# A change to a kernel

A Trainium2 kernel in raw Bass. Each change is traced through the code before it is run; then its result is given, and at the end why.

## The inputs

From the reference program:

~~~python
D_MODEL = 1024
BATCH = 1
SEQ = 512
DEPTH = 1
N_BRANCH = 4
MIX = D_MODEL // 4
ML_HEADS = 4
ML_DH = MIX // ML_HEADS
ML_CHUNK = 64
GLA_HEADS = 4
GLA_DH = MIX // GLA_HEADS
GLA_RANK = 16
GLA_TAU = 16.0
GLA_CHUNK = 16
CONF_WIDTH = 31
SC_WIDTH = 3
FFN_WIDTH = 3
FFN_HIDDEN = ((8 * D_MODEL // 3 + 255) // 256) * 256
EPS = 1e-6
IN_SPLITS = (
    ("ml_q", MIX), ("ml_k", MIX), ("ml_v", MIX), ("ml_o", MIX),
    ("ml_i", ML_HEADS), ("ml_f", ML_HEADS),
    ("gla_q", MIX), ("gla_k", MIX), ("gla_v", MIX), ("gla_r", MIX), ("gla_a", GLA_RANK),
    ("conf", 2 * MIX),
    ("sc", 3 * MIX),
    ("gate", N_BRANCH * D_MODEL),
)
IN_WIDTH = sum(w for _, w in IN_SPLITS)
POOL_WIDTH = D_MODEL // 2
POOL_GROUPS = 4
POOL_GROUP_DIM = POOL_WIDTH // POOL_GROUPS
POOL_WINDOWS = (2, 4, 8, 16)
N_HEADS = 8
HEAD_DIM = 64
ATTN_WIDTH = N_HEADS * HEAD_DIM
ROT_DIM = HEAD_DIM // 4
ROPE_THETA = 500000.0
IDX_HEADS = 8
IDX_DIM = 64
TOPK_MAX = 256
Q_BLOCK = 128
def setup_inputs(seed=0):
    out = dict(first_inputs(seed))
    for name, value in second_inputs(seed + 1).items():
        if name != "x":
            out[name + "_2"] = value
    return out
def setup_inputs(seed=0):
    import zlib
    import numpy as np
    out = dict(_drawn_inputs(seed))
    spreads = {}
    factors = {'tm_post_g': 3.066,
     'cm_post_g': 3.112,
     'ml_i_bias': 64.0,
     'ml_norm_g': 7.443,
     'gla_a_bias': 6.866,
     'gla_norm_g': 6.089,
     'conf_dw_b': 8.0,
     'conf_ln_g': 6.412,
     'conf_ln_b': 34.152,
     'conf_out_b': 25.09,
     'merge_gate_b': 8.0,
     'conv_b_2': 4.422,
     'norm_mix_g_2': 2.955,
     'norm_ffn_g_2': 3.384}
    for name, (base, spread) in spreads.items():
        noise = np.random.default_rng([zlib.crc32(name.encode()), seed]).standard_normal(out[name].shape)
        drawn = base * np.exp(spread * noise) if base else spread * noise
        out[name] = __import__('jax').numpy.asarray(drawn.astype(out[name].dtype))
    for name, factor in factors.items():
        out[name] = (out[name] * factor).astype(out[name].dtype)
    return out
~~~

## The kernel

This version passes the check below. Parts that the changes do not touch are left out, as marked.

~~~python
import numpy as np
import concourse.bass as bass
from concourse import mybir
from contextlib import ExitStack
FP32 = mybir.dt.float32
F32R = mybir.dt.float32r
U32 = mybir.dt.uint32
ALU = mybir.AluOpType
ACT = mybir.ActivationFunctionType
AX = mybir.AxisListType
P = 128
D = 1024
S = 512
KT = D // P
# ... lines 15 to 37 left out
VECTORS = [
# ... lines 39 to 47 left out
for _g, _group in enumerate(VECTORS):
# ... lines 49 to 98 left out
        self.bank, self.n, self.full = bank, n, None
# ... lines 100 to 121 left out
ORDER = {0: tuple(range(8)), 1: tuple(range(8)), 2: (7, 0, 1, 2, 3, 4, 5, 6), 3: tuple(range(8))}
def program(nc, A, out):
    ctx = ExitStack()
    with ctx:
        def sb(name, shape, dt=FP32):
            return ctx.enter_context(nc.sbuf_tensor(name, shape, dt))
        sems = {}
        def sem(name):
            if name not in sems:
                sems[name] = ctx.enter_context(nc.semaphore(name))
            return sems[name]
        raw = [sb(f"w_raw{i}", [P, UNIT]) for i in range(2)]
        w_hi = [sb(f"w_hi{i}", [P, UNIT], F32R) for i in range(2)]
        w_lo = [sb(f"w_lo{i}", [P, UNIT], F32R) for i in range(2)]
        x = sb("x", [P, KT, S])
        h_hi = sb("h_hi", [P, KT, S], F32R)
        h_lo = sb("h_lo", [P, KT, S], F32R)
        y_hi = sb("y_hi", [P, 4, S], F32R)
        y_lo = sb("y_lo", [P, 4, S], F32R)
        cst = sb("cst", [P, N_CONST])
        par = sb("par", [P, len(VECTORS) * P])
        mod = sb("mod", [P, 48])
        gain = sb("gain", [P, 5, KT])
        sq = sb("sq", [P, 2, S])
        rstd = sb("rstd", [P, S])
        tbuf = sb("tbuf", [P, 2, S])
        small = sb("small", [P, 256])
        bias_if = sb("bias_if", [MH, 2])
        gl_low = sb("gl_low", [GC, S + MIX])
        WORK = 17936
        work = sb("work", [P, WORK])
        bank = [ctx.enter_context(nc.psum_tensor(f"bank{b}", [P, 512], FP32)) for b in range(8)]
        def area(at, *shape):
            n = int(np.prod(shape))
            assert at + n <= WORK, (at, n)
            v = work[:, at:at + n]
            if len(shape) == 2:
                v = v.rearrange("p (a b) -> p a b", a=shape[0])
            if len(shape) == 3:
                v = v.rearrange("p (a b c) -> p a b c", a=shape[0], b=shape[1])
            return v
        def const(name):
            at, n = CONST_AT[name]
            return cst[:, at:at + n]
        def col(name, i=0, n=1):
            at = COLUMN[name]
            return par[:, at + i:at + i + n]
        ident = const("ident")
        x_tok, rows_in = area(0, TT, D), area(4096, len(VECTORS), P)
        ada_first = [area(4864 + UNIT * k, KT, 2 * P) for k in range(6)]
        gates, merged = area(0, KT, S), area(KT * S, KT, S)
        sc_z, sc_c, sc_acc = area(0, MT, 2 + S), area(1040, MT, S), area(2080, MT, S)
        cf_u, cf_s, cf_acc = area(4096, MT, 30 + S), area(5184, MT, S), area(6208, MT, S)
        R = 2 * KT * S
        ada_later = [area(R + UNIT * k, KT, 2 * P) for k in range(4)]
        def ada_place(n):
            return ada_first[n % 6] if n < 8 else ada_later[(n + 2) % 4]
# ... lines 179 to 186 stand in the diff
                base, _, tap = name.partition("/")
                a = A[base]
                if tap:
                    src = a[0, int(tap), :].rearrange("(t p) -> t p", p=P)
                elif len(a.shape) == 3:
                    src = a[0].rearrange("k (t p) -> (k t) p", p=P)
                else:
                    src = a[0].rearrange("(t p) -> t p", p=P)
                eng.dma_start(rows_in[r:r + n, g, :], src).then_inc(sem(f"vec_in{g}"), 16)
                r += n
        ADA_LOADED = {(0, 0): (8, 9), (0, 1): (10, 11), (0, 2): (12, 13), (0, 4): (14, 15),
                      (1, 0): (16, 17), (1, 1): (18, 19), (1, 2): (20, 21), (1, 3): (22, 23)}
        ADA_TURNED = {(0, 2): (8, 9), (0, 3): (10, 11), (0, 4): (12, 13),
                      (1, 1): (14, 15), (1, 2): (16, 17), (1, 3): (18, 19), (1, 4): (20, 21)}
        ml_q, ml_k, ml_o = area(R, MT, S), area(R + 1024, MT, S), area(R + 2048, MT, S)
        ml_v = area(R + 3072, TT, MH * (HD + 1))
        ml_p, ml_h, ml_nm = area(R + 4112, 2, TT, S), area(R + 8208, TT, MIX), area(R + 9232, S)
        ml_rows = area(R + 4112, 6, S)
        gl_q, gl_k, gl_r, gl_v = area(R, MT, S), area(R + 1024, MT, S), area(R + 2048, MT, S), area(R + 3072, TT, MIX)
        gl_bs, gl_e, gl_kd = area(R + 4096, MT, S), area(R + 5120, 2, S), area(R + 6144, MT, S)
        gl_u, gl_ab = area(R + 4096, HD, NC), area(R + 6144, HD, NC)
        gl_sq, gl_at, gl_o = area(R + 8192, S), area(R + 8704, TT, P), area(R + 9216, S)
        gl_a = small[:, 128:128 + MT * NC]
        gl_kdt = sq
        hid, cbuf, ybuf = area(0, FT, S), area(FT * S, 2, 2, S), area(FT * S + 4 * S, KT, S)
        pool_t, pooled = area(0, 3, 16 + S), area(1584, POOL_G, S)
        iq, ik = area(4096, 4, S), area(6144, S)
        at_q, at_k, at_v = area(R, 4, S), area(R + 2048, 4, S), area(R + 4096, TT, S)
        masks = [area(R + 6144 + P * (qt * (qt + 1) // 2), (qt + 1) * P) for qt in range(TT)]
        at_s, at_pt, pool_w = area(R + 7424, 2, S), area(R + 8448, 2, S), area(R + 7424, POOL_G, P)
        o_tok, gain_final = area(0, TT, D), area(FT * S + 4 * S, D)
        c_act, ml_gt, ml_mt, ml_d, ml_ms = small[:, 0:8], small[:, 48:64], small[:, 64:80], small[:, 96:100], small[:, 100:116]
        one = small[:, 249:250]
        iw_t, at_m, at_sum = small[:, 16:48], small[:, 192:208], small[:, 208:224]
        fin_s, eps = small[:, 224:236], small[:, 255:256]
        loaded = [sem("w_loaded0"), sem("w_loaded1")]
        hi_done = sem("w_hi_done")
        parted = [sem("w_parted0"), sem("w_parted1")]
        w_used = sem("w_used")
        full = [sem(f"bank_full{b}") for b in range(8)]
        read = [sem(f"bank_read{b}") for b in range(8)]
        def wait_full(eng, t, i=0):
            s, n, step = t.full
            eng.wait_ge(s, n + i * step)
        def wait_read(eng, t, i=0):
            eng.wait_ge(read[t.bank], t.n + i)
        def wait_free(pe, t, i=0):
            if t.n > 1:
                pe.wait_ge(read[t.bank], t.n - 1 + i)
        def done(ins, t):
            ins.then_inc(t.full[0], 1)
        def release(ins, t):
            ins.then_inc(read[t.bank], 1)
        class Chain:
            def __init__(self, eng, name):
                self.eng, self.sem, self.n = eng, sem(name), 0
            def tick(self, ins):
# ... lines 244 to 269 left out
        tiles, T = Tiles(), {}
# ... lines 271 to 275 left out
        take("xT", AUX, KT)
        take("ss0", HOLD)
        take("vec", AUX, len(VECTORS) - 1)
# ... lines 279 to 361 left out
        def _(sp):
# ... lines 363 to 395 left out
            for n in range(8):
                if n == 6:
                    for g in range(1, len(VECTORS)):
# ... lines 399 to 435 left out
        def _(pool):
# ... lines 437 to 442 left out
            wait_full(pool, T["xT"][KT - 1])
# ... lines 444 to 468 left out
            def hidden(n):
                pool.nop().then_inc(sem("hid" + n), 1)
# ... lines 471 to 477 left out
            pool.wait_ge(sem("x_ready"), 3 * KT)
# ... lines 479 to 490 left out
                if n >= 8 and n % 2 == 0:
                    lo(U["iq"] + (n - 8) // 2 + 1)
                wait_full(pool, T["rope"][n])
                pool.tensor_tensor(tbuf[:, n % 2, :], tbuf[:, n % 2, :], const("rope_cos"), ALU.mult).then_inc(sem("rope_kept"), 1)
            for u in range(U["ikw"] + 2, U["up2"] + 1):
                lo(u)
            pool.wait_ge(sem("x_ready"), 4 * KT)
            pool.dma_start(gain_final, A["norm_final_g_2"].partition_broadcast(P)).then_inc(sem("gain_in"), 16)
            hidden("2")
        @block.scalar
        def _(act):
            ch = Chain(act, "act_step")
            vector_load(act, 0)
            for tt in range(TT):
                act.dma_start(x_tok[:, tt, :], A["x"][0, tt * P:(tt + 1) * P, :]).then_inc(sem("x_in"), 16)
            def split(u, i=0, units=0):
                act.wait_ge(loaded[u % 2], loaded_at(u) + (i * 16 if units else 0))
                if u >= 2:
                    act.wait_ge(w_used, u - 1 + i)
                act.activation(w_hi[u % 2][:, :], raw[u % 2][:, :], ACT.Copy).then_inc(hi_done, 1)
            sqn = [0]
            def square(src):
                n = sqn[0]
                if n >= 2:
                    act.wait_ge(sem("sq_used"), n - 1)
                sqn[0] += 1
                return act.activation(sq[:, n % 2, :], src, ACT.Square)
            def squares(k):
                for c in range(KT):
                    act.wait_ge(sem("x_ready"), KT * k + c + 1)
                    c = ORDER[k][c]
                    square(x[:, c, :]).then_inc(sem("sq_ready"), 1)
            def rsqrt(t, src=None):
                wait_full(act, t)
                ch.link(act.activation(rstd[:, :], bank[t.bank][:, :], ACT.Ln, bias=eps))
                act.activation(rstd[:, :], rstd[:, :], ACT.Exp, scale=-0.5).then_inc(read[t.bank], 1)
            hn = [0]
            def norm_hi(shift=None):
                for c in range(KT):
                    hn[0] += 1
                    act.wait_ge(sem("h_t"), hn[0])
                    b = 0.0 if shift is None else mod[:, shift + c:shift + c + 1]
                    act.activation(h_hi[:, c, :], tbuf[:, c % 2, :], ACT.Identity, bias=b).then_inc(sem("h_hi"), 1)
            def y_split(src, k, n):
                act.wait_ge(sem("y_src"), n)
                act.activation(y_hi[:, k, :], src, ACT.Copy).then_inc(sem("y_hi"), 1)
            def out_of(t, dst, func, **kw):
                wait_full(act, t)
                src = bank[t.bank][:, :]
                if len(dst.shape) == 3:
                    src = src[:, 0:dst.shape[1] * dst.shape[2]].rearrange("p (a b) -> p a b", a=dst.shape[1])
                release(act.activation(dst, src, func, **kw), t)
            def gate_step(name, c, bias, u, used):
                split(u + 1)
                for k in range(2):
                    cc = 2 * c + k
                    if used is not None:
                        wait_read(act, T[used][cc])
# ... lines 549 to 555 stand in the diff
            norm_hi(0)
            u = U["sc"]
            split(u + 1)
            for c in range(2):
                out_of(T["sc"][c], sc_c[:, c, :], ACT.Copy)
            for k in (2, 3, 4):
                split(u + k)
            for c in range(2):
                out_of(T["conf"][c], cf_s[:, c, :], ACT.Sigmoid)
            split(IFA)
            split(U["ml"])
            for k in range(2):
                y_split(sc_acc[:, k, :], k, k + 1)
            t = T["ifa"][0]
            wait_full(act, t)
            act.wait_ge(sem("bias_in"), 48)
            act.activation(gl_low[:, 0:S], bank[t.bank][64:64 + GC, :], ACT.Copy)
            act.activation(ml_rows[0:MH, 0, :], bank[t.bank][0:MH, :], ACT.Identity, bias=bias_if[:, 0:1])
            ch.link(act.activation(ml_rows[0:MH, 1, :], bank[t.bank][32:32 + MH, :], ACT.Identity, bias=bias_if[:, 1:2]))
            ch.link(act.activation(ml_rows[0:MH, 2, :], ml_rows[0:MH, 1, :], ACT.Abs))
            ch.link(act.activation(ml_rows[0:MH, 2, :], ml_rows[0:MH, 2, :], ACT.Exp, scale=-1.0))
            release(act.activation(ml_rows[0:MH, 2, :], ml_rows[0:MH, 2, :], ACT.Ln, bias=1.0), t)
            u = U["ml"]
            for k, (dst, func, scale) in enumerate(((ml_q, ACT.Copy, LOWER), (ml_k, ACT.Copy, 1.0), (None, None, None),
                                                    (ml_o, ACT.Sigmoid, 1.0))):
                split(u + k + 1)
                if dst is not None:
                    for c in range(2):
                        out_of(T["ml"][2 * k + c], dst[:, c, :], func, scale=scale)
            for c in range(2):
                act.wait_ge(sem("cf_centered"), c + 1)
                act.activation(cf_s[:, c, :], cf_acc[:, c, :], ACT.Square).then_inc(sem("cf_sq"), 1)
            def raw_gate(name, cc, bias=None):
                out_of(T[name][cc], gates[:, cc, :], ACT.Identity, **({} if bias is None else {"bias": col("merge_gate_b", bias + cc)}))
            def open_gates(name):
                for cc in range(KT):
                    wait_read(act, T[name][cc])
                    act.activation(gates[:, cc, :], gates[:, cc, :], ACT.Sigmoid).then_inc(sem(f"{name}_open"), 1)
            act.wait_ge(sem("ml_cols"), 1)
            act.activation(ml_mt, ml_mt, ACT.Exp, scale=-1.0).then_inc(sem("ml_floor"), 1)
            for n in range(MH * TT):
                h, j = divmod(n, TT)
                N = S - j * P
                if n == CF_VAR_AT + 1:
                    rsqrt(T["cf_var"][0])
                wait_full(act, T["ml_d"][n])
                if n >= 2:
                    wait_read(act, T["ml_qk"][n - 2])
                release(act.activation(tbuf[:, n % 2, 0:N], bank[T["ml_d"][n].bank][:, 0:N], ACT.Exp,
                                       bias=ml_gt[:, j * MH + h:j * MH + h + 1]), T["ml_d"][n])
                if GATE3_AFTER.get(n, 1) % 2 == 0:
                    split(U["gate3"] + GATE3_AFTER[n] // 2 + 1)
                if n - 2 in GATE3_AFTER:
                    raw_gate("gate3", GATE3_AFTER[n - 2], 3 * KT)
            split(U["gate3"] + 4)
            act.wait_ge(sem("ml_ms"), 1)
            ch.link(act.activation(ml_ms, ml_ms, ACT.Ln, scale=1.0 / HD, bias=eps))
            act.activation(ml_ms, ml_ms, ACT.Exp, scale=-0.5).then_inc(sem("ml_rs"), 1)
# ... lines 614 to 616 left out
            for c in range(2):
                act.wait_ge(sem("cf_scaled"), c + 1)
                ch.link(act.activation(cf_acc[:, c, :], cf_acc[:, c, :], ACT.Silu, bias=col("conf_ln_b", c)))
                act.activation(y_hi[:, 2 + c, :], cf_acc[:, c, :], ACT.Copy).then_inc(sem("y_hi"), 1)
# ... lines 621 to 634 left out
            for c in range(2):
                out_of(T["gla"][c], gl_q[:, c, :], ACT.Copy, scale=LOWER)
            TAU = 1.0 / 16.0
            for c in range(MT):
# ... lines 639 to 641 left out
                if c:
                    for k in range(2):
                        out_of(T["gla"][2 + k], gl_k[:, k, :], ACT.Copy)
# ... lines 645 to 659 left out
            def gla_squares(c):
# ... lines 661 to 665 left out
                act.activation(gl_o, bank[t.bank][:, :], ACT.Copy)
# ... lines 667 to 691 left out
            def merged_hi(n):
                for c in range(KT):
                    act.wait_ge(sem("added"), KT * n + c + 1)
                    act.activation(h_hi[:, c, :], merged[:, c, :], ACT.Copy).then_inc(sem("h_hi"), 1)
            def keep_and_square(name, order):
                for c in order:
                    t = T[name][c]
                    wait_full(act, t)
                    act.activation(ybuf[:, c, :], bank[t.bank][:, :], ACT.Copy)
                    n = sqn[0]
                    act.wait_ge(sem("sq_used"), n - 1)
                    act.activation(sq[:, n % 2, :], bank[t.bank][:, :], ACT.Square).then_inc(read[t.bank], 1)
# ... lines 704 to 709 left out
            squares(1)
            rsqrt(T["ss2"][0])
            norm_hi(3 * KT)
            def ffn(n, taps, bias):
# ... lines 714 to 729 left out
                def part_hi(d, i=0, at=None):
# ... lines 731 to 734 left out
                    act.activation(y_hi[:, k:k + 2, :].rearrange("p a b -> p (a b)"), work[:, bass.ds(i * (2 * S) + d * 2 * S, 2 * S)],
                                   ACT.Copy).then_inc(sem("down_hi" + n), 1)
# ... lines 737 to 750 left out
            squares(2)
# ... lines 752 to 754 left out
            act.wait_ge(sem("x_ready"), 3 * KT)
            for g in range(POOL_G):
# ... lines 757 to 760 left out
                out_of(T["pool"][g], pool_t[:, 0, 16:16 + S], ACT.Copy)
# ... lines 762 to 772 left out
            for name, scale in (("q", LOWER), ("k", 1.0)):
                for c in range(4):
# ... lines 775 to 777 left out
                    out_of(T[name][c], tbuf[:, k, :], ACT.Copy, scale=scale)
            for c in range(2):
                split(U["v"] + c + 1)
            for c in range(4):
# ... lines 782 to 784 left out
                out_of(T["iq"][c], tbuf[:, k, :], ACT.Copy)
# ... lines 786 to 789 left out
            act.activation(rstd[0:NH2, :], bank[t.bank][HD:HD + NH2, :], ACT.Copy, scale=float(NH2) ** -0.5)
            act.activation(tbuf[0:HD, k, :], bank[t.bank][0:HD, :], ACT.Copy)
            release(act.activation(tbuf[HD:P, k, :], bank[t.bank][0:HD, :], ACT.Copy), t)
# ... lines 793 to 815 left out
                act.activation(at_s[:, n % 2, 0:N], at_s[:, n % 2, 0:N], ACT.Exp, bias=at_m[:, n % 16:n % 16 + 1],
                               accum_out=at_sum[:, n % 16:n % 16 + 1]).then_inc(sem("at_exp"), 1)
            def at_turned(n):
                N, t = (n // NH2 + 1) * P, T["pt"][n]
                wait_full(act, t)
                if n >= 2:
                    act.wait_ge(sem("at_pv"), n - 1)
                release(act.activation(at_pt[:, n % 2, 0:N], bank[t.bank][:, 0:N], ACT.Copy), t)
            for n in range(HEADS + 4):
                if n < HEADS:
                    at_exponentials(n)
                if 1 <= n <= HEADS:
                    at_turned(n - 1)
                if n and ga_step(n - 1) is not None:
                    cc = ga_step(n - 1)
                    wait_read(act, T["yp"][cc])
                    raw_gate("ga", cc)
                if ga_step(n) is not None and ga_step(n) % 2 == 0:
                    split(U["ga"] + ga_step(n) // 2 + 1)
                if out_step(n) is not None:
                    qt = out_step(n)
                    t = T["oT"][qt]
                    wait_full(act, t)
                    act.activation(y_hi[:, :, qt * P:(qt + 1) * P], bank[t.bank][:, :].rearrange("p (a b) -> p a b", a=4), ACT.Copy)\
                        .then_inc(sem("y_hi"), 1)
            split(U["ya"] + 1)
            open_gates("ga")
            split(U["ya"] + 2)
            merged_hi(3)
            for c in range(4):
                split(U["wo2"] + c + 1)
            squares(3)
            rsqrt(T["ss5"][0])
            norm_hi()
            ffn("2", ("conv_w_2/0", "conv_w_2/1", "conv_w_2/2"), "conv_b_2")
            for n in range(2 * TT):
                t = T["fin"][n]
                wait_full(act, t)
                act.activation(h_hi[:, n, :], bank[t.bank][:, :], ACT.Square, accum_out=fin_s[:, n:n + 1]).then_inc(sem("fin_sq"), 1)
            act.wait_ge(sem("fin_sum"), 1)
            r = fin_s[:, 2 * TT:3 * TT]
            ch.link(act.activation(r, r, ACT.Ln, scale=1.0 / D, bias=eps))
            act.activation(r, r, ACT.Exp, scale=-0.5).then_inc(sem("fin_rstd"), 1)
        @block.tensor
        def _(pe):
            def weights_ready(u, i=0):
                pe.wait_ge(parted[u % 2], u // 2 + 1 + i)
            def three(dst, u, at, n, hi, lo, first, last):
                s = u % 2
                pe.matmul(dst, w_hi[s][:, at:at + n], hi, start=first, stop=False)
                pe.matmul(dst, w_hi[s][:, at:at + n], lo, start=False, stop=False)
                return pe.matmul(dst, w_lo[s][:, at:at + n], hi, start=False, stop=last)
            def three_v(dst, u, at, n, hi, lo, first, last):
                s = u % 2
                pe.matmul(dst, hi, w_hi[s][:, at:at + n], start=first, stop=False)
                pe.matmul(dst, lo, w_hi[s][:, at:at + n], start=False, stop=False)
                return pe.matmul(dst, hi, w_lo[s][:, at:at + n], start=False, stop=last)
# ... lines 873 to 879 stand in the diff
                else:
                    pe.wait_ge(sem("ada_summed"), summed(n))
                for k in range(2):
                    at = 2 * (n - first) + k
                    for r in range(KT if alone else 1):
                        mm = pe.matmul(bank[t.bank][:, at:at + 1], ada_place(n)[:, r, k * P:(k + 1) * P],
                                       c_act[:, r:r + 1] if alone else one, start=r == 0, stop=r == KT - 1 or not alone)
                mm.then_inc(sem("ada_turned"), 1)
            hseen = [0]
            def column_unit(u, tl, kt=KT, hi=h_hi, lo=h_lo, i=0, j=0, rows=P, fresh=False, at=0):
                weights_ready(u, j)
                C = UNIT // kt
                for n, t in enumerate(tl):
                    wait_free(pe, t, j)
                    for k in range(kt):
                        if fresh and n == 0:
                            pe.wait_ge(sem("h_ready"), hseen[0] + k + 1)
                        mm = three(bank[t.bank][0:rows, :], u, k * C + (at + n) * P, rows, hi[:, k, :], lo[:, k, :], k == 0, k == kt - 1)
                    done(mm, t)
                if fresh:
                    hseen[0] += kt
            def column_tile(name, n):
                column_unit(U[name] + n // 2, [T[name][n]], at=n % 2)
            def token_unit(u, tl):
                weights_ready(u)
                for n, t in enumerate(tl):
                    wait_free(pe, t)
                    for m in range(2):
                        for k in range(KT):
                            tok = slice((2 * n + m) * P, (2 * n + m + 1) * P)
                            mm = three_v(bank[t.bank][:, m * 256:(m + 1) * 256], u, k * 256, 256, h_hi[:, k, tok], h_lo[:, k, tok],
                                         k == 0, k == KT - 1)
                    done(mm, t)
            def turn(t, parts):
                wait_free(pe, t)
                for at, src in parts:
                    r, n = src.shape[0], src.shape[1]
                    mm = pe.transpose(bank[t.bank][0:n, at:at + r], src, ident[0:r, 0:r])
                done(mm, t)
            sn = [0]
            def mean_square(t, banks=None, cs=range(KT)):
                if cs[0] == 0:
                    wait_free(pe, t)
                for c in cs:
                    n = sn[0]
                    if banks is None:
                        mean_square.direct += 1
                        pe.wait_ge(sem("sq_ready"), mean_square.direct)
                    else:
                        wait_read(pe, banks[c])
                    mm = pe.matmul(bank[t.bank][:, :], const("ones_d"), sq[:, n % 2, :], start=c == 0, stop=c == KT - 1)
                    mm.then_inc(sem("sq_used"), 1)
                    sn[0] += 1
            mean_square.direct = 0
            pe.wait_ge(sem("consts_in"), 16)
            def turn_vectors(g):
                pe.wait_ge(sem(f"vec_in{g}"), 16 * len(VECTORS[g]))
                turn(T["vec"][g], [(0, rows_in[0:sum(n for _, n in VECTORS[g]), g, :])])
            turn_vectors(0)
# ... lines 939 to 945 stand in the diff
            for n in range(8):
                ada_columns(T["ada0"][0], n, 0)
            u = U["sc"]
            for k in range(3):
                column_unit(u + k, T["sc"][2 * k:2 * k + 2], fresh=k == 0)
            for k in range(2):
                column_unit(U["conf"] + k, T["conf"][2 * k:2 * k + 2])
            column_unit(IFA, T["ifa"])
            for k in range(3):
                (token_unit if k == 2 else column_unit)(U["ml"] + k, T["ml"][2 * k:2 * k + 2])
            def conformer_mean(t, src, there):
                wait_free(pe, t)
                for c in range(MT):
                    pe.wait_ge(there, c + 1)
                    mm = pe.matmul(bank[t.bank][:, :], const("ones_mix"), src[:, c, :], start=c == 0, stop=c == MT - 1)
                done(mm, t)
            pe.wait_ge(sem("ml_gates"), 1)
            turn(T["ml_cols"][0], [(r * 16 + j * MH, ml_rows[0:MH, 4 + r, j * P:(j + 1) * P]) for r in range(2) for j in range(TT)])
            column_unit(U["ml"] + 3, T["ml"][6:8])
            conformer_mean(T["cf_mu"][0], cf_acc, sem("cf_conv"))
            def ml_scores(h, j):
                n = h * TT + j
                t, N, lo = T["ml_d"][n], S - j * P, (h % 2) * HD
                wait_free(pe, t)
                pe.matmul(bank[t.bank][:, 0:N], const("sel")[0:MH, h * P:(h + 1) * P], ml_nm[0:MH, j * P:S], start=True, stop=False)
                done(pe.matmul(bank[t.bank][:, 0:P], ident, const("causal_st"), start=False, stop=True), t)
                t = T["ml_qk"][n]
                wait_free(pe, t)
                done(pe.matmul(bank[t.bank][:, 0:N], ml_k[lo:lo + HD, h // 2, j * P:(j + 1) * P], ml_q[lo:lo + HD, h // 2, j * P:S],
                               start=True, stop=True), t)
            def ml_values(h):
                t = T["ml_n"][h]
                wait_free(pe, t)
                for i in range(TT):
                    wait_read(pe, T["ml_qk"][h * TT + i])
                    for j in range(i + 1):
                        mm = pe.matmul(bank[t.bank][:, i * (HD + 1):(i + 1) * (HD + 1)], ml_p[:, h % 2, j, i * P:(i + 1) * P],
                                       ml_v[:, j, h * (HD + 1):(h + 1) * (HD + 1)], start=j == 0, stop=j == i)
                done(mm, t)
            for c in range(2):
                wait_read(pe, T["ml"][c])
                wait_read(pe, T["ml"][2 + c])
                wait_read(pe, T["ml"][4 + c])
            for n in range(MH * TT):
                h, j = divmod(n, TT)
                if n == CF_VAR_AT:
                    conformer_mean(T["cf_var"][0], cf_s, sem("cf_sq"))
                ml_scores(h, j)
                if h and j == 1:
                    ml_values(h - 1)
                if n in GATE3_AFTER:
                    column_tile("gate3", GATE3_AFTER[n])
            ml_values(MH - 1)
            for cc in (6, 7):
                column_tile("gate3", cc)
            pe.wait_ge(sem("ml_normed"), 1)
            for c in range(MT):
                turn(T["ml_hT"][c], [(i * P, ml_h[:, i, c * P:(c + 1) * P]) for i in range(TT)])
# ... lines 1004 to 1090 left out
            for c in range(4):
# ... lines 1092 to 1095 left out
                if c:
                    mean_square(T["ss1"][0], T["wo"], (2 * c - 2, 2 * c - 1))
            mean_square(T["ss1"][0], T["wo"], (6, 7))
            mean_square(T["ss2"][0])
# ... lines 1100 to 1129 left out
            mean_square(T["ss3"][0], [T["down1"][c] for c in READ_FIRST])
            mean_square(T["ss4"][0])
# ... lines 1132 to 1199 left out
                    wait_free(pe, o)
                for kb in range(qt + 1):
                    mm = pe.matmul(bank[o.bank][:, h * HD:(h + 1) * HD], at_pt[:, n % 2, kb * P:(kb + 1) * P],
                                   at_v[:, kb, h * HD:(h + 1) * HD], start=kb == 0, stop=kb == qt)
                mm.then_inc(sem("at_pv"), 1)
            for n in range(HEADS + 4):
                if n < HEADS:
                    scores(n)
                if 1 <= n <= HEADS:
                    turn_weights(n - 1)
                if 2 <= n <= HEADS + 1:
                    weigh_values(n - 2)
                if ga_step(n) is not None:
                    column_tile("ga", ga_step(n))
                if out_step(n) is not None:
                    qt = out_step(n)
                    pe.wait_ge(sem("o_scaled"), qt + 1)
                    turn(T["oT"][qt], [(c * P, tbuf[:, qt % 2, c * P:(c + 1) * P]) for c in range(4)])
            pe.wait_ge(sem("y_lo"), 8 + POOL_G + TT)
            proj_units("ya")
            for c in range(4):
                column_unit(U["wo2"] + c, T["wo2"][2 * c:2 * c + 2], fresh=c == 0)
            mean_square(T["ss5"][0])
            ffn("2")
            for k in range(2):
                for tt in range(TT):
                    pe.wait_ge(sem("x_ready"), 4 * KT + 4 * (k + 1))
                    turn(T["fin"][tt + TT * k], [(c * P, x[:, 4 * k + c, tt * P:(tt + 1) * P]) for c in range(4)])
        @block.vector
        def _(dve):
            ch = Chain(dve, "dve_step")
            def lo(u, i=0):
                dve.wait_ge(hi_done, u + 1 + i)
                dve.tensor_tensor(w_lo[u % 2][:, :], raw[u % 2][:, :], w_hi[u % 2][:, :].bitcast(FP32), ALU.subtract)\
                   .then_inc(parted[u % 2], 1)
            hn, rs = [0], [0]
            def norm_lo(ss, gains, shift=None):
                wait_read(dve, T[ss][0])
                for c in range(KT + 1):
                    if c < KT:
                        if c >= 2:
                            dve.wait_ge(sem("h_ready"), hn[0])
                        dve.scalar_tensor_tensor(out=tbuf[:, c % 2, :], in0=x[:, c, :], scalar=gains[:, c:c + 1], in1=rstd[:, :],
                                                 op0=ALU.mult, op1=ALU.mult).then_inc(sem("h_t"), 1)
                    if c:
                        k = c - 1
                        hn[0] += 1
                        dve.wait_ge(sem("h_hi"), hn[0])
                        dve.scalar_tensor_tensor(out=h_lo[:, k, :], in0=tbuf[:, k % 2, :],
                                                 scalar=0.0 if shift is None else mod[:, shift + k:shift + k + 1],
                                                 in1=h_hi[:, k, :].bitcast(FP32), op0=ALU.add, op1=ALU.subtract)\
                           .then_inc(sem("h_ready"), 1)
            def y_lo_of(src, k, n):
                dve.wait_ge(sem("y_hi"), n)
                dve.tensor_tensor(y_lo[:, k, :], src, y_hi[:, k, :].bitcast(FP32), ALU.subtract).then_inc(sem("y_lo"), 1)
            def take_vectors(g):
                t, n = T["vec"][g], sum(m for _, m in VECTORS[g])
# ... lines 1257 to 1269 stand in the diff
                ch.link(dve.tensor_scalar(unit[:, 0, :], unit[:, 0, :], c_act[:, 0:1], None, ALU.mult))
                for k in range(1, KT):
                    ins = dve.scalar_tensor_tensor(out=unit[:, 0, :], in0=unit[:, k, :], scalar=c_act[:, k:k + 1], in1=unit[:, 0, :],
                                                   op0=ALU.mult, op1=ALU.add)
                    if k < KT - 1:
                        ch.link(ins)
                ins.then_inc(sem("ada_summed"), 1)
# ... lines 1277 to 1284 stand in the diff
                                         op0=ALU.add, op1=ALU.mult)
            wait_read(dve, T["ada0"][0])
            ch.link(dve.scalar_tensor_tensor(out=gain[:, 0, :], in0=mod[:, KT:2 * KT], scalar=1.0, in1=col("tm_pre_g", 0, KT),
                                             op0=ALU.add, op1=ALU.mult))
            norm_lo("ss0", gain[:, 0, :], 0)
            u = U["sc"]
            dve.wait_ge(sem("pads"), 2)
            for c in range(2):
                t = T["sc"][2 + c]
                wait_read(dve, T["sc"][c])
                wait_full(dve, t)
                release(dve.tensor_tensor(sc_z[:, c, 2:2 + S], bank[t.bank][:, :], sc_c[:, c, :], ALU.mult), t)
            for c in range(2):
                wait_read(dve, T["sc"][2 + c])
                ch.tick(dve.tensor_scalar(sc_acc[:, c, :], sc_z[:, c, 2:2 + S], col("sc_dw_w", 2 * MT + c), None, ALU.mult))
            for tap in (1, 0):
                for c in range(2):
                    dve.wait_ge(ch.sem, ch.n - 1)
                    ch.tick(dve.scalar_tensor_tensor(out=sc_acc[:, c, :], in0=sc_z[:, c, tap:tap + S], scalar=col("sc_dw_w", tap * MT + c),
                                                     in1=sc_acc[:, c, :], op0=ALU.mult, op1=ALU.add))
            for c in range(2):
                t = T["sc"][4 + c]
                wait_full(dve, t)
                dve.wait_ge(ch.sem, ch.n)
                release(dve.tensor_tensor(sc_acc[:, c, :], bank[t.bank][:, :], sc_acc[:, c, :], ALU.mult), t)
            for c in range(2):
                wait_read(dve, T["sc"][4 + c])
                dve.nop().then_inc(sem("y_src"), 1)
            for c in range(2):
                t = T["conf"][2 + c]
                wait_read(dve, T["conf"][c])
                wait_full(dve, t)
                release(dve.tensor_tensor(cf_u[:, c, 30:30 + S], bank[t.bank][:, :], cf_s[:, c, :], ALU.mult), t)
            for c in range(2):
                wait_read(dve, T["conf"][2 + c])
                ch.tick(dve.tensor_scalar(cf_acc[:, c, :], cf_u[:, c, 0:S], col("conf_dw_w", c), col("conf_dw_b", c), ALU.mult, ALU.add))
            for k in range(2):
                y_lo_of(sc_acc[:, k, :], k, k + 1)
            def conf_taps(a, b):
                for tap in range(a, b):
                    for c in range(2):
                        dve.wait_ge(ch.sem, ch.n - 1)
                        ins = dve.scalar_tensor_tensor(out=cf_acc[:, c, :], in0=cf_u[:, c, tap:tap + S], scalar=col("conf_dw_w", tap * MT + c),
                                                       in1=cf_acc[:, c, :], op0=ALU.mult, op1=ALU.add)
                        ch.tick(ins)
            TAPS_FIRST = 12
            conf_taps(1, TAPS_FIRST)
            r = lambda k: ml_rows[0:MH, k, :]
            nm = ml_nm[0:MH, :]
            wait_read(dve, T["ifa"][0])
            ch.tick(dve.memset(r(5), 1.0))
            ch.link(dve.tensor_scalar(r(3), r(1), 0.0, None, ALU.min))
            ch.link(dve.tensor_tensor(r(3), r(3), r(2), ALU.subtract))
            ch.link(dve.tensor_tensor_scan(r(1), r(5), r(3), 0.0, ALU.mult, ALU.add))
            ch.link(dve.tensor_tensor(r(4), r(0), r(1), ALU.subtract))
            ch.link(dve.tensor_tensor_scan(nm, r(4), r(4), 0.0, ALU.max, ALU.max))
            ch.link(dve.tensor_tensor(r(5), r(1), nm, ALU.add))
            ch.link(dve.tensor_scalar(nm, nm, -1.0, None, ALU.mult))
            dve.nop().then_inc(sem("ml_gates"), 1)
            conf_taps(TAPS_FIRST, CONF_W)
            dve.wait_ge(ch.sem, ch.n)
            for c in range(2):
                dve.nop().then_inc(sem("cf_conv"), 1)
# ... lines 1348 to 1361 left out
            dve.nop().then_inc(read[t.bank], 1)
# ... lines 1363 to 1367 left out
            dve.nop().then_inc(read[t.bank], 1)
# ... lines 1369 to 1404 left out
            for c in range(MT):
# ... lines 1406 to 1411 left out
                dve.nop().then_inc(sem("y_src"), 1)
# ... lines 1413 to 1455 left out
            for c in range(MT):
# ... lines 1457 to 1462 left out
                dve.nop().then_inc(sem("gl_scaled"), 1)
# ... lines 1464 to 1512 left out
            for n in range(8, 14):
                ada_sum(n, ada_place(n))
            gated("y0")
            for n in range(14, 22):
                ada_sum(n, ada_place(n))
# ... lines 1518 to 1524 left out
            for n in (22, 23):
                ada_sum(n, ada_place(n))
# ... lines 1527 to 1533 left out
            def residual(ss, k, order):
                wait_read(dve, T[ss][0])
                for n in range(KT + 1):
# ... lines 1537 to 1540 left out
                    if n:
                        c = order[n - 1]
                        dve.wait_ge(ch.sem, ch.n - (1 if n < KT else 0))
                        dve.tensor_tensor(x[:, c, :], x[:, c, :], ybuf[:, c, :], ALU.add).then_inc(sem("x_ready"), 1)
# ... lines 1545 to 1584 left out
            for g in range(POOL_G):
# ... lines 1586 to 1599 left out
                dve.nop().then_inc(sem("pooled"), 1)
            for g in range(POOL_G):
# ... lines 1602 to 1608 left out
                dve.nop().then_inc(read[t.bank], 1)
# ... lines 1610 to 1677 left out
            def at_scaled(qt):
# ... lines 1679 to 1688 left out
                dve.nop().then_inc(sem("o_scaled"), 1)
            def at_lo(qt):
# ... lines 1691 to 1696 left out
                dve.nop().then_inc(read[t.bank], 1)
# ... lines 1698 to 1708 left out
            for c in range(4):
                for k in range(2):
                    t = T["wo2"][2 * c + k]
                    wait_full(dve, t)
                    dve.tensor_tensor(x[:, 2 * c + k, :], bank[t.bank][:, :], x[:, 2 * c + k, :], ALU.add).then_inc(sem("x_ready"), 1)
                    dve.wait_ge(sem("x_ready"), 3 * KT + 2 * c + k + 1)
                    dve.nop().then_inc(read[t.bank], 1)
            norm_lo("ss5", col("norm_ffn_g_2", 0, KT))
            ffn("2", ("conv_w_2/0", "conv_w_2/1"))
            for c in range(KT):
                t = T["down2"][c]
                wait_full(dve, t)
                dve.tensor_tensor(x[:, c, :], bank[t.bank][:, :], x[:, c, :], ALU.add).then_inc(sem("x_ready"), 1)
                dve.wait_ge(sem("x_ready"), 4 * KT + c + 1)
                dve.nop().then_inc(read[t.bank], 1)
# ... lines 1724 to 1727 left out
            for tt in range(TT):
# ... lines 1729 to 1734 left out
                dve.nop().then_inc(sem("out_ready"), 1)
# ... lines 1736 to 1754 left out
~~~

## The check

Each version is built for the chip and then run in the instruction-level simulator with its race detector on. The run must end, and the outputs must be finite and agree with the reference within bounds. A version can fail by a data race, a semaphore race, a deadlock, NaN or inf, wrong values, a read of memory that it has not written, or a refusal by the build. The simulator fills memory that was never written with NaN and refuses most reads of bytes that still belong to an earlier tile.

## Change 1, to the kernel above

~~~diff
--- before.py
+++ after.py
@@ -179,8 +179,9 @@
         def ada_load(eng, n):
             eng.dma_start(ada_place(n), A["ada_w"][0][:, n * 2 * P:(n + 1) * 2 * P].rearrange("(k p) n -> p k n", p=P))\
                .then_inc(sem(f"ada_in{n % 8}"), 16)
+        ADA_BY_PE = (2, 5)
         def summed(n):
-            return n // 2 + 1 if n < 8 else n - 3
+            return n + 1 - sum(m < n for m in ADA_BY_PE)
         def vector_load(eng, g):
             r = 0
             for name, n in VECTORS[g]:
@@ -549,7 +550,12 @@
                     out_of(T[name][cc], gates[:, cc, :], ACT.Sigmoid, **({} if bias is None else {"bias": col("merge_gate_b", bias + cc)}))
             wait_read(act, T["vec"][0])
             act.activation(c_act, col("c", 0, KT), ACT.Silu).then_inc(sem("c_act"), 1)
-            squares(0)
+            for c in range(KT):
+                wait_full(act, T["xT"][c])
+                act.activation(x[:, c, :], bank[T["xT"][c].bank][:, :], ACT.Copy).then_inc(sem("x_ready"), 1)
+                act.wait_ge(sem("x_ready"), c + 1)
+                act.nop().then_inc(read[T["xT"][c].bank], 1)
+                square(x[:, c, :]).then_inc(sem("sq_ready"), 1)
             split(0)
             act.wait_ge(sem("eps_set"), 2)
             rsqrt(T["ss0"][0])
@@ -873,7 +879,7 @@
             def ada_columns(t, n, first):
                 if n == first:
                     wait_free(pe, t)
-                alone = n < 8 and n % 2
+                alone = n in ADA_BY_PE
                 if alone:
                     pe.wait_ge(sem(f"ada_in{n}"), 16)
                     pe.wait_ge(sem("c_act"), 1)
@@ -939,7 +945,9 @@
             pe.wait_ge(sem("x_in"), 16 * TT)
             for c in range(KT):
                 turn(T["xT"][c], [(tt * P, x_tok[:, tt, c * P:(c + 1) * P]) for tt in range(TT)])
-            mean_square(T["ss0"][0])
+                if c >= 2:
+                    mean_square(T["ss0"][0], cs=(c - 2,))
+            mean_square(T["ss0"][0], cs=(KT - 2, KT - 1))
             for g in range(1, len(VECTORS)):
                 turn_vectors(g)
             pe.wait_ge(sem("eps_set"), 2)
@@ -1257,13 +1265,6 @@
                 wait_full(dve, t)
                 release(dve.tensor_copy(par[:, g * P:g * P + n], bank[t.bank][:, 0:n]), t)
             take_vectors(0)
-            for c in range(KT):
-                wait_full(dve, T["xT"][c])
-                dve.tensor_copy(x[:, c, :], bank[T["xT"][c].bank][:, :]).then_inc(sem("x_ready"), 1)
-                dve.wait_ge(sem("x_ready"), c + 1)
-                dve.nop().then_inc(read[T["xT"][c].bank], 1)
-            for g in range(1, len(VECTORS)):
-                take_vectors(g)
             dve.wait_ge(sem("c_act"), 1)
             def ada_sum(n, unit):
                 dve.wait_ge(sem(f"ada_in{n % 8}"), 16 * (n // 8 + 1))
@@ -1277,8 +1278,12 @@
             def ada_out(t, at, n):
                 wait_full(dve, t)
                 release(dve.tensor_tensor(mod[:, at:at + n], bank[t.bank][:, 0:n], col("ada_b", at, n), ALU.add), t)
-            for n in range(0, 8, 2):
-                ada_sum(n, ada_place(n))
+            for n in range(8):
+                if n == 4:
+                    for g in range(1, len(VECTORS)):
+                        take_vectors(g)
+                if n not in ADA_BY_PE:
+                    ada_sum(n, ada_place(n))
             ada_out(T["ada0"][0], 0, 2 * KT)
             def scale_gain(k, g, s):
                 dve.scalar_tensor_tensor(out=gain[:, k, :], in0=mod[:, s:s + KT], scalar=1.0, in1=col(g, 0, KT),
~~~

### Trace

**Step 1. The hunks.**
- `ADA_BY_PE = (2, 5)` and `summed(n)`: thresholds on `ada_summed`.
- ACT: `squares(0)` becomes a loop that copies bank `xT[c]` to `x`, increments `x_ready` and `read[bank]`, and squares into `sq`.
- PE `ada_columns`: `alone` selects units 2 and 5 instead of 1, 3, 5, 7.
- PE: `mean_square(T["ss0"][0])` is cut into calls interleaved with the `xT` turns.
- DVE: the `xT` copy loop and the early `take_vectors(1..)` go.
- DVE: sums run for 0, 1, 3, 4, 6, 7, with `take_vectors(1..)` before unit 4.

**Step 2. Does `summed` match the increments?** Each `ada_sum` increments `ada_summed` once, in the order 0, 1, 3, 4, 6, 7, 8, 9 and so on. The formula gives 0→1, 1→2, 3→3 (one m below), 4→4, 6→7−2=5, 7→6, 8→7, 22→21. Before unit 8 there are six increments, so unit 8 is the seventh. Every value agrees, and PE's `ada_summed` thresholds never get ahead of DVE.

**Step 3. Units summed by PE.** For n=2 and n=5 PE waits `ada_in{n}` ≥ 16 and `c_act` ≥ 1, then runs eight matmuls per column over `ada_place(2)` and `ada_place(5)`, with `start=r == 0` and `stop=r == KT - 1`. A start clears written bits over the bank, but earlier columns are already complete and nothing accumulates onto them again. For the other units one matmul multiplies row 0 by `one`. That operand must be set: PE passes `eps_set` ≥ 2 before the loop, as it already did for even units. The operand kinds are the same as before; only the indices change.

**Step 4. Slot reuse: units 6 and 7 land in slots 0 and 1.** Slot 1 now has DVE writing `unit[:, 0, :]` for n=1 and PE reading it afterwards; before, PE alone read it. If the load of 7 waits on `ada_turned` ≥ 2, it comes after PE's read, which itself comes after the sum. The load's wait is in the left-out lines of the `sp` block, so its exact form is not visible. `ada_turned` still rises once per unit in order 0 to 7, and a PE-consumption wait was needed before for slot 1 as well, because PE was then its only reader. The printed lines show no failure.

**Step 5. ACT's copy loop.** For c=0: `wait_full` on `xT[0]`, copy to `x[:, 0, :]` with `x_ready`→1, wait `x_ready` ≥ 1, nop increments `read`, square reads `x`. The nop alone is not a completion signal, but the wait on the copy's own increment precedes it, so the bank is released after the read. The square reads `x` behind the same wait, which closes the same-engine read-after-write. An ACT read of fp32 PSUM into SBUF is legal.

**Step 6. Does the interleave of PE and ACT lock?** `sq` has two halves; square n≥2 waits `sq_used` ≥ n−1.
- PE: turns 0, 1, 2, then `mean_square` for c=0 waits `sq_ready` ≥ 1. ACT reaches square 0 after turn 0 only. Even if `AUX` held one bank, turn 1 needs only the release of tile 0, which ACT gives before any square that must wait.
- Square 2 needs `sq_used` ≥ 1, given by c=0 after turn 2. ACT's copy 2 precedes square 2 and needs turn 2, already issued.
- Middle: after turn 5 PE does c=3, needing square 3, which needs `sq_used` ≥ 2, from c=1 after turn 3.
- Last: square 7 needs `sq_used` ≥ 6, from c=5 after turn 7; then cs (6, 7) finish.

No cycle appears.

**Step 7. Is the accumulation in `ss0` intact?** `cs[0] == 0` holds only for the first call, so `wait_free` runs once. `start` is at c=0 and `stop` at c=7. `sn` and `mean_square.direct` advance 1 to 8 as before, and `sq[:, n % 2]` matches ACT's counter. The transposes between go to `AUX` tiles while `ss0` is in `HOLD`. If the two pools shared a bank, a transpose's start would wipe the sum's bits. The pool lists are in left-out lines; two names passed to `take` suggest distinct sets, and nothing printed puts them together.

**Step 8. Who orders `x` for DVE now?** DVE no longer writes `x` and no longer waits `x_ready` here. Its first read is in `norm_lo("ss0", ...)`, after `wait_read(dve, T["ss0"][0])`. That increment sits on ACT's `rsqrt` Exp, issued after ACT itself waited `x_ready` ≥ 8. So all eight copies are complete and ordered. Later increments of `x_ready` by DVE come after this point, so `squares(1)` waiting 9 cannot be met by other increments.

**Step 9. `read[bank]` from two engines.** ACT releases `xT`, DVE releases `vec`. Could they arrive out of order in one bank? PE's `turn` of a `vec` or `xT` tile does `wait_free` for the preceding tile in its bank, so each release follows the one before it. Ordered.

**Step 10. Late `take_vectors`.** PE's `turn_vectors(1..)` may stall until DVE frees an `AUX` bank, which now needs sums 0, 1 and 3. Those need `c_act` and `ada_in` 0, 1, 3, whose slots need no reuse; `c_act` comes from ACT after `vec[0]` only. The vector loads stand at `if n == 6:` in `sp`. DVE takes them before unit 4, ahead of `ada_sum(6)`, whose load depends on PE having turned unit 0. PE gets there after the vectors are turned. If the wait for slot 0 stands after those vector loads, no cycle forms; that line is left out, but PE turned all vectors before unit 0 in the old order too, so the vectors had to precede it.

**Step 11. `par` on DVE.** `ada_out` reads `col("ada_b")`, written by `take_vectors(g)`. The Trainium skill's VectorE page warns that same-engine order does not make a read after a write safe. Here `ada_out` waits `ada0` full, which follows PE's wait on `ada_summed` = 6, incremented by a sum issued after the copies and after many chain waits. That closes it. `c_act` uses group 0, taken first.

**Step 12. Work-area overlap.** `sc_z` overlays `x_tok`. Pool still has `wait_full(pool, T["xT"][KT - 1])`, and DVE's later writes follow ACT, which saw every `xT` full. `cf_s` overlays `ada_first`; it is written after PE's first conformer tile, hence after all eight ada units.

**Step 13. Weighing.** Counts, handshakes and operand rules close. The riskiest new access is DVE's read of ACT-written `x`, closed by `wait_read(dve, T[ss][0])`. What remains is unseen: the slot wait in `sp` and the `HOLD`/`AUX` banks. The forecast is a pass.

Verdict before the run: it passes the check (chance of passing: 86 in 100).

### Result

The version passed the check.

## Why change 1 passed

A near version deadlocked:

~~~text
DeadlockException: Deadlock detected!
simulate(): machine quiescent with 66 timeline(s) still parked — deadlock:
  core 0 I-2246: parked on SemWait { wait: SyncWait { sync_type: semaphore, id: 119, ant_name: Some("bank_read5"), wait_mode: sem_ge_imm, wait_value: Some(2), wait_reg: None }, receive_overhead_ns: 29 }
  core 0 I-447: parked on SemWait { wait: SyncWait { sync_type: semaphore, id: 112, ant_name: Some("bank_full6"), wait_mode: sem_ge_imm, wait_value: Some(3), wait_reg: None }, receive_overhead_ns: 35 }
~~~

From that version to this one:

~~~diff
--- before.py
+++ after.py
@@ -946,5 +946,7 @@
             for c in range(KT):
                 turn(T["xT"][c], [(tt * P, x_tok[:, tt, c * P:(c + 1) * P]) for tt in range(TT)])
-            mean_square(T["ss0"][0])
+                if c >= 2:
+                    mean_square(T["ss0"][0], cs=(c - 2,))
+            mean_square(T["ss0"][0], cs=(KT - 2, KT - 1))
             for g in range(1, len(VECTORS)):
                 turn_vectors(g)
~~~

The most fragile place is the two-half `sq` buffer. In the new ACT loop, copying `xT[c]`, releasing its bank and squaring it share one queue. From its third trip, `square` waits `sq_used` ≥ n-1, which only PE's `mean_square` raises. PE must therefore consume squares while it is still turning tiles.

`if c >= 2: mean_square(T["ss0"][0], cs=(c - 2,))` does this. After turn 2, PE consumes square 0, which frees square 2, and the pattern repeats to the last pair. ACT can then reach each bank release that PE's next `wait_free` needs, even with one bank.

The near version called `mean_square` once, after all eight turns. ACT released tiles 0, 1 and 2, issued squares 0 and 1, then stopped at square 2 waiting `sq_used` ≥ 1. Tile 3 was never copied. The parked `bank_read5` ≥ 2 is likely PE in `wait_free` for a bank's third tile, and `bank_full6` ≥ 3 likely a consumer of a tile never turned, perhaps Pool's `wait_full(pool, T["xT"][KT - 1])`. The message names neither engine.

In the starting kernel the same single call was safe because DVE did the copies and releases, and never waited on `sq_used`. The rule comes from the code's waits; the message shows two parked waits that fit the cycle, and the repair that ends the deadlock changes only where PE calls `mean_square`.

The trace in hindsight. The forecast was right. Step 6 decided it: it ran the turns, squares and `sq_used` thresholds by hand and found that turn 2 is followed by the consumption that square 2 needs. Recounted, its values hold: square 2 needs 1, square 3 needs 2, square 7 needs 6. Step 2's six increments before unit 8 also hold. Steps 4, 7 and 10 rested on left-out lines: the slot wait in `sp`, the `HOLD` and `AUX` lists, and the order of vector loads. The pass settles those for the simulator only; a chip was not run. Step 13 named the read of `x` as riskiest, while the near version shows the `sq` handshake broke.

To carry over. When a copy that frees a producer's bank moves onto an engine that also waits for that producer to drain a small buffer, check by hand that the producer drains it before it needs the next free bank.
